# Final MoE combine moved onto the tensor engine, with the tail's buffers and stores rearranged

A Trainium2 kernel in raw Bass, reviewed for correctness before it was run.

## The reference

~~~python
import jax, jax.numpy as jnp
from jax import lax
import numpy as np
D_MODEL = 1024
BATCH = 1
SEQ = 1024
DEPTH = 1
N_HEADS = 8
HEAD_DK = 128
HEAD_DV = 128
KEY_DIM = N_HEADS * HEAD_DK
VAL_DIM = N_HEADS * HEAD_DV
QKV_CONV = 4
CHUNK = 64
SC_DIM = D_MODEL
SC_CONV = 3
N_GROUPS = 4
EXPERTS_PER_GROUP = 8
N_EXPERTS = N_GROUPS * EXPERTS_PER_GROUP
TOP_K = 2
D_EXPERT = 512
MOE_BLOCK = 128
N_MOD = 6
EPS = 1e-6
IN_WIDTHS = (2 * KEY_DIM + VAL_DIM, VAL_DIM, N_HEADS, N_HEADS, SC_DIM, SC_DIM, SC_DIM, D_MODEL, D_MODEL)
IN_TOTAL = 2 * KEY_DIM + 2 * VAL_DIM + 2 * N_HEADS + 3 * SC_DIM + 2 * D_MODEL
kernel_name = "hybrid_gdn_shortconv_hmoe_adaln"
def rmsnorm(x, g):
    xf = x.astype(jnp.float32)
    y = xf * lax.rsqrt(jnp.mean(xf * xf, axis=-1, keepdims=True) + EPS)
    return (y * g.astype(jnp.float32)).astype(x.dtype)
def l2norm(x):
    return x * lax.rsqrt(jnp.sum(x * x, axis=-1, keepdims=True) + EPS)
def causal_depthwise_conv(x, w):
    k_w, ch = w.shape
    return lax.conv_general_dilated(
        x, w[:, None, :].astype(x.dtype), window_strides=(1,), padding=((k_w - 1, 0),),
        dimension_numbers=("NWC", "WIO", "NWC"), feature_group_count=ch)
def split_cols(y):
    idx = np.cumsum(np.array(IN_WIDTHS))[:-1].tolist()
    return jnp.split(y, idx, axis=-1)
def gated_delta_rule_chunked(q, k, v, g, beta):
    bsz, t_len, h, dk = q.shape
    dv = v.shape[-1]
    n = t_len // CHUNK
    q = l2norm(q) * (dk ** -0.5)
    k = l2norm(k)
    def to_chunks(t):
        return t.reshape(bsz, n, CHUNK, h, -1).transpose(0, 3, 1, 2, 4)
    q, k, v = to_chunks(q), to_chunks(k), to_chunks(v)
    g = jnp.cumsum(g.reshape(bsz, n, CHUNK, h).transpose(0, 3, 1, 2), axis=-1)
    beta = beta.reshape(bsz, n, CHUNK, h).transpose(0, 3, 1, 2)[..., None]
    causal = jnp.tril(jnp.ones((CHUNK, CHUNK), bool))
    strict = jnp.tril(jnp.ones((CHUNK, CHUNK), bool), k=-1)
    diff = g[..., :, None] - g[..., None, :]
    decay = jnp.where(causal, jnp.exp(jnp.where(causal, diff, 0.0)), 0.0)
    k_beta = k * beta
    a = jnp.where(strict, jnp.einsum('bhnik,bhnjk->bhnij', k_beta, k) * decay, 0.0)
    eye = jnp.eye(CHUNK, dtype=a.dtype)
    t_inv = lax.linalg.triangular_solve(eye + a, jnp.broadcast_to(eye, a.shape),
                                        left_side=True, lower=True, unit_diagonal=True)
    u = jnp.einsum('bhnij,bhnjv->bhniv', t_inv, v * beta)
    w = jnp.einsum('bhnij,bhnjk->bhnik', t_inv, k_beta * jnp.exp(g)[..., None])
    intra = jnp.einsum('bhnik,bhnjk->bhnij', q, k) * decay
    q_dec = q * jnp.exp(g)[..., None]
    g_last = g[..., -1]
    k_dec = k * jnp.exp(g_last[..., None] - g)[..., None]
    def step(state, inp):
        u_n, w_n, q_n, intra_n, k_n, dec_n = inp
        v_new = u_n - jnp.einsum('bhck,bhkv->bhcv', w_n, state)
        o_n = jnp.einsum('bhck,bhkv->bhcv', q_n, state) + jnp.einsum('bhcs,bhsv->bhcv', intra_n, v_new)
        state = state * dec_n[..., None, None] + jnp.einsum('bhck,bhcv->bhkv', k_n, v_new)
        return state, o_n
    xs = tuple(jnp.moveaxis(t, 2, 0) for t in (u, w, q_dec, intra, k_dec, jnp.exp(g_last)))
    s0 = jnp.zeros((bsz, h, dk, dv), jnp.float32)
    _, o = lax.scan(step, s0, xs)
    return o.transpose(1, 0, 3, 2, 4).reshape(bsz, t_len, h, dv)
def hybrid_mixer(h, w_in, conv_qkv_w, a_log, dt_bias, onorm_g, w_proj_a, conv_sc_w, w_proj_b, w_out):
    bsz, t_len, _ = h.shape
    qkv, z, b_lg, a_lg, s_b, s_c, s_x, g_a, g_b = split_cols(h @ w_in)
    qkv = jax.nn.silu(causal_depthwise_conv(qkv, conv_qkv_w)).astype(jnp.float32)
    q, k, v = jnp.split(qkv, [KEY_DIM, 2 * KEY_DIM], axis=-1)
    q = q.reshape(bsz, t_len, N_HEADS, HEAD_DK)
    k = k.reshape(bsz, t_len, N_HEADS, HEAD_DK)
    v = v.reshape(bsz, t_len, N_HEADS, HEAD_DV)
    beta = jax.nn.sigmoid(b_lg.astype(jnp.float32))
    g = -jnp.exp(a_log.astype(jnp.float32)) * jax.nn.softplus(a_lg.astype(jnp.float32) + dt_bias.astype(jnp.float32))
    o = gated_delta_rule_chunked(q, k, v, g, beta)
    o = o * lax.rsqrt(jnp.mean(o * o, axis=-1, keepdims=True) + EPS) * onorm_g.astype(jnp.float32)
    o = o * jax.nn.silu(z.astype(jnp.float32).reshape(bsz, t_len, N_HEADS, HEAD_DV))
    y_a = o.reshape(bsz, t_len, VAL_DIM).astype(h.dtype) @ w_proj_a
    y_b = (s_b * causal_depthwise_conv(s_c * s_x, conv_sc_w)) @ w_proj_b
    merged = jax.nn.sigmoid(g_a) * y_a + jax.nn.sigmoid(g_b) * y_b
    return merged @ w_out
def hierarchical_moe(h, w_group, b_group, w_expert, b_expert, w1, w3, w2):
    bsz, t_len, d = h.shape
    tok = h.reshape(-1, d)
    m = tok.shape[0]
    g_logits = (tok @ w_group).astype(jnp.float32) + b_group.astype(jnp.float32)
    g_sel = jnp.argmax(g_logits, axis=-1)
    p_group = jnp.take_along_axis(jax.nn.softmax(g_logits, axis=-1), g_sel[:, None], axis=-1)
    e_logits = ((tok @ w_expert).astype(jnp.float32) + b_expert.astype(jnp.float32)).reshape(m, N_GROUPS, EXPERTS_PER_GROUP)
    e_logits = jnp.take_along_axis(e_logits, g_sel[:, None, None], axis=1)[:, 0]
    top_v, top_i = lax.top_k(e_logits, TOP_K)
    wts = p_group * jax.nn.softmax(top_v, axis=-1)
    flat_e = (g_sel[:, None] * EXPERTS_PER_GROUP + top_i).reshape(-1)
    n_rows = m * TOP_K
    order = jnp.argsort(flat_e)
    sorted_e = flat_e[order]
    tok_idx = order // TOP_K
    wts_sorted = wts.reshape(-1)[order]
    sizes = jnp.bincount(flat_e, length=N_EXPERTS)
    padded = ((sizes + MOE_BLOCK - 1) // MOE_BLOCK) * MOE_BLOCK
    pad_end = jnp.cumsum(padded)
    pad_start = pad_end - padded
    start = jnp.cumsum(sizes) - sizes
    dest = pad_start[sorted_e] + (jnp.arange(n_rows) - start[sorted_e])
    n_blocks = -(-n_rows // MOE_BLOCK) + N_EXPERTS
    cap = n_blocks * MOE_BLOCK
    buf_tok = jnp.full((cap,), m, jnp.int32).at[dest].set(tok_idx.astype(jnp.int32))
    buf_w = jnp.zeros((cap,), tok.dtype).at[dest].set(wts_sorted.astype(tok.dtype))
    block_expert = jnp.clip(jnp.searchsorted(pad_end, jnp.arange(n_blocks) * MOE_BLOCK, side='right'), 0, N_EXPERTS - 1)
    tok_pad = jnp.concatenate([tok, jnp.zeros((1, d), tok.dtype)], axis=0)
    xs = tok_pad[buf_tok].reshape(n_blocks, MOE_BLOCK, d)
    def expert_block(args):
        xb, e = args
        hid = jax.nn.silu(xb @ w1[e]) * (xb @ w3[e])
        return hid @ w2[e]
    ys = lax.map(expert_block, (xs, block_expert)).reshape(cap, d)
    out = jax.ops.segment_sum(ys * buf_w[:, None], buf_tok, num_segments=m + 1)[:m]
    return out.reshape(bsz, t_len, d)
def setup_inputs(seed: int = 0) -> dict:
    key = jax.random.key(seed)
    ks = jax.random.split(key, 32)
    f32 = jnp.float32
    L, D = DEPTH, D_MODEL
    def nrm(k, shape, fan_in, gain=1.0):
        return gain * (fan_in ** -0.5) * jax.random.normal(k, shape, f32)
    def gain_init(k, shape):
        return 1.0 + 0.02 * jax.random.normal(k, shape, f32)
    dt = jnp.exp(jax.random.uniform(ks[8], (L, N_HEADS), f32, float(np.log(1e-3)), float(np.log(1e-1))))
    return {
        "x": jax.random.normal(ks[0], (BATCH, SEQ, D), f32),
        "c": jax.random.normal(ks[1], (BATCH, D), f32),
        "w_ada": nrm(ks[2], (L, D, N_MOD * D), D, 0.5),
        "b_ada": 0.02 * jax.random.normal(ks[3], (L, N_MOD * D), f32),
        "norm1_g": gain_init(ks[4], (L, D)),
        "w_in": nrm(ks[5], (L, D, IN_TOTAL), D),
        "conv_qkv_w": nrm(ks[6], (L, QKV_CONV, 2 * KEY_DIM + VAL_DIM), QKV_CONV),
        "a_log": jnp.log(jax.random.uniform(ks[7], (L, N_HEADS), f32, 1.0, 16.0)),
        "dt_bias": dt + jnp.log(-jnp.expm1(-dt)),
        "onorm_g": gain_init(ks[9], (L, HEAD_DV)),
        "w_proj_a": nrm(ks[10], (L, VAL_DIM, D), VAL_DIM),
        "conv_sc_w": nrm(ks[11], (L, SC_CONV, SC_DIM), SC_CONV),
        "w_proj_b": nrm(ks[12], (L, SC_DIM, D), SC_DIM),
        "w_out": nrm(ks[13], (L, D, D), D),
        "norm2_g": gain_init(ks[14], (L, D)),
        "w_group": nrm(ks[15], (L, D, N_GROUPS), D),
        "b_group": 0.01 * jax.random.normal(ks[16], (L, N_GROUPS), f32),
        "w_expert": nrm(ks[17], (L, D, N_EXPERTS), D),
        "b_expert": 0.01 * jax.random.normal(ks[18], (L, N_EXPERTS), f32),
        "w1": nrm(ks[19], (L, N_EXPERTS, D, D_EXPERT), D),
        "w3": nrm(ks[20], (L, N_EXPERTS, D, D_EXPERT), D),
        "w2": nrm(ks[21], (L, N_EXPERTS, D_EXPERT, D), D_EXPERT),
        "normf_g": gain_init(ks[22], (D,)),
    }
def reference(x, c, w_ada, b_ada, norm1_g, w_in, conv_qkv_w, a_log, dt_bias, onorm_g, w_proj_a,
              conv_sc_w, w_proj_b, w_out, norm2_g, w_group, b_group, w_expert, b_expert, w1, w3, w2, normf_g):
    c_act = jax.nn.silu(c)
    for l in range(DEPTH):
        mod = (c_act @ w_ada[l] + b_ada[l])[:, None, :]
        sh1, sc1, gt1, sh2, sc2, gt2 = jnp.split(mod, N_MOD, axis=-1)
        h = rmsnorm(x, norm1_g[l]) * (1.0 + sc1) + sh1
        x = x + gt1 * hybrid_mixer(h, w_in[l], conv_qkv_w[l], a_log[l], dt_bias[l], onorm_g[l],
                                   w_proj_a[l], conv_sc_w[l], w_proj_b[l], w_out[l])
        h = rmsnorm(x, norm2_g[l]) * (1.0 + sc2) + sh2
        x = x + gt2 * hierarchical_moe(h, w_group[l], b_group[l], w_expert[l], b_expert[l], w1[l], w3[l], w2[l])
    return rmsnorm(x, normf_g)
_drawn_inputs = setup_inputs
def setup_inputs(seed=0):
    import zlib
    import numpy as np
    out = dict(_drawn_inputs(seed))
    spreads = {}
    factors = {'norm1_g': 5.88,
     'onorm_g': 64.0,
     'norm2_g': 27.997,
     'b_group': 64.0,
     'b_expert': 64.0,
     'normf_g': 7.878}
    for name, (base, spread) in spreads.items():
        noise = np.random.default_rng([zlib.crc32(name.encode()), seed]).standard_normal(out[name].shape)
        drawn = base * np.exp(spread * noise) if base else spread * noise
        out[name] = __import__('jax').numpy.asarray(drawn.astype(out[name].dtype))
    for name, factor in factors.items():
        out[name] = (out[name] * factor).astype(out[name].dtype)
    return out
~~~

## The kernel before

This version passed the check below.

Parts that the change does not touch are left out, as marked.

~~~python
from contextlib import ExitStack
import concourse.bass as bass
from concourse import mybir
ALU = mybir.AluOpType
ACT = mybir.ActivationFunctionType
AX = mybir.AxisListType
F32 = mybir.dt.float32
F32R = mybir.dt.float32r
I32 = mybir.dt.int32
P = 128
HALF = 512
N_MOD = 6
TOP_K = 2
CHUNK = 2048
FAR = 1048576.0
HUGE = 3e38
EPS = 1e-6
def weight_stream():
    phases = {"conv": (8, (0, 1, 2)), "gate_b": (8, (0, 1)), "head": (8, (0, 1, 2, 0, 1)), "merge": (4, (0, 1))}
    stream, base, arrivals = {}, 0, [0, 0, 0]
    for name, (iters, slots) in phases.items():
        per, tiles = len(slots), []
# ... lines 23 to 31 left out
def decoder_block(nc, x, c, w_ada, b_ada, norm1_g, w_in, conv_qkv_w, a_log, dt_bias, onorm_g, w_proj_a,
                  conv_sc_w, w_proj_b, w_out, norm2_g, w_group, b_group, w_expert, b_expert, w1, w3, w2,
                  normf_g, out):
    _, T, D = x.shape
    KD = D // P
    TT = T // P
    H = a_log.shape[1]
    QKV_TAPS = conv_qkv_w.shape[1]
    SC_TAPS = conv_sc_w.shape[1]
# ... lines 41 to 43 left out
    NG = w_group.shape[2]
    NE = w_expert.shape[2]
    F = w1.shape[3]
    FT = F // P
    MAX_OVER = TOP_K * T // P - 1
    BLOCKS = NE + MAX_OVER + 2
    SLOTS = 3
    LEVELS = [1, 2, 4, 8, 16, 32, 64]
# ... lines 52 to 58 left out
    merged_b_d = nc.dram_tensor("merged_b_d", [D, T], F32, kind="Internal").ap()
    gate_a_d = nc.dram_tensor("gate_a_d", [D, T], F32, kind="Internal").ap()
    o_hi_d = nc.dram_tensor("o_hi_d", [D, T], F32, kind="Internal").ap()
    o_lo_d = nc.dram_tensor("o_lo_d", [D, T], F32, kind="Internal").ap()
    m_hi_d = nc.dram_tensor("m_hi_d", [D, T], F32, kind="Internal").ap()
    mod_d = nc.dram_tensor("mod_d", [N_MOD * D // P, P], F32, kind="Internal").ap()
    h2_d = nc.dram_tensor("h2_d", [T, D], F32, kind="Internal").ap()
    y_d = nc.dram_tensor("y_d", [T * TOP_K, D], F32, kind="Internal").ap()
    m_lo_d = nc.dram_tensor("m_lo_d", [D, T], F32, kind="Internal").ap()
# ... lines 68 to 88 left out
    G_LOG, G_BETA, G_NBETA, G_KBG, G_KDEC, G_LAST = range(6)
# ... lines 90 to 101 left out
    END = 229376
# ... lines 103 to 108 left out
    W_HI = top[0] - SLOTS * KD * P * 4
    w_lo = at("w_lo", [P, SLOTS, KD, P], F32R)
    SCRATCH = top[0]
# ... lines 112 to 115 left out
    ADA_B = top[0]
# ... lines 117 to 142 left out
    QPAD = QKV_TAPS - 1
# ... lines 144 to 146 left out
    X = at("X", [P, TT, P])
    Y = at("Y", [P, TT, P])
    LX = at("LX", [P, TT, P])
# ... lines 150 to 156 left out
    S = at("S", [P, P])
# ... lines 158 to 191 left out
    IDS = top[0]
# ... lines 193 to 200 left out
    R_E = [P, TT, NE]
# ... lines 202 to 224 left out
    blk_one = at("blk_one", [P, TT, BLOCKS])
    blk_ids = at("blk_ids", [P, TOP_K, TT, 2, BLOCKS])
    id_f = at("id_f", [P, 2, BLOCKS])
    id_far = at("id_far", [P, 2, BLOCKS])
    assert top[0] <= END
    NRAW, NSPLIT, PER = 6, 3, 6
    top[0] = SB0 + CONST
    mw_raw = [at(f"mw_raw{n}", [P, CHUNK]) for n in range(NRAW)]
    xg = at("xg", [P, 2, D])
    y_sb = at("y_sb", [P, 2, D])
    assert top[0] <= R1
    top[0] = R1B
    xT_hi = at("xT_hi", [P, KD, P], F32R)
    xT_lo = at("xT_lo", [P, KD, P], F32R)
    hid = at("hid", [P, F])
    gate_act = at("gate_act", [P, F])
    hidT_hi = at("hidT_hi", [P, FT, P], F32R)
    hidT_lo = at("hidT_lo", [P, FT, P], F32R)
    gt2_row = at("gt2_row", [P, D])
    nf_row = at("nf_row", [P, D])
    assert top[0] <= IDS
    top[0] = R2
    mw_hi, mw_lo = [], []
    for n in range(NSPLIT):
        mw_hi.append(at(f"mw_hi{n}", [P, CHUNK], F32R))
        mw_lo.append(at(f"mw_lo{n}", [P, CHUNK], F32R))
    assert top[0] <= END
    top[0] = SB0 + CONST
    y_t = at("y_t", [P, 4, TOP_K, D])
    y_acc = at("y_acc", [P, 2, D])
    y_sq = at("y_sq", [P, D])
    res = at("res", [P, 2, D])
    stat3 = at("stat3", [P, 3, TT])
    assert top[0] <= R1
    ctx = ExitStack()
    with ctx:
        def sem(name):
            return ctx.enter_context(nc.semaphore(name))
        ps = ctx.enter_context(nc.psum_tensor("ps", [P, 8, HALF], F32))
        waits_passed = sem("waits_passed")
        params_in = sem("params_in")
        masks_done = sem("masks_done")
        pool_step = sem("pool_step")
        rows_turned = sem("rows_turned")
        cols_ready = sem("cols_ready")
        ada_in = [sem(f"ada_in{s}") for s in range(3)]
        ada_step = sem("ada_step")
        ada_used = sem("ada_used")
        mod_ready = sem("mod_ready")
        x_in = [sem(f"x_in{s}") for s in range(2)]
        x_squared = sem("x_squared")
        x_root = sem("x_root")
# ... lines 277 to 374 left out
        mw_in = [sem(f"mw_in{n}") for n in range(NRAW)]
        mw_hi_done = sem("mw_hi_done")
        mw_lo_done = sem("mw_lo_done")
        mw_used = sem("mw_used")
        tok_ready = sem("tok_ready")
        pair_ready = sem("pair_ready")
        xg_in = [sem(f"xg_in{n}") for n in range(2)]
        xT_mm = sem("xT_mm")
        xT_hi_done = sem("xT_hi_done")
        xT_lo_done = sem("xT_lo_done")
        gate_silu = sem("gate_silu")
        hid_done = sem("hid_done")
        hT_mm = sem("hT_mm")
        hT_hi_done = sem("hT_hi_done")
        hT_lo_done = sem("hT_lo_done")
        y_copied = sem("y_copied")
        y_out = [sem(f"y_out{n}") for n in range(2)]
        yg_in = [sem(f"yg_in{n}") for n in range(4)]
        y_scaled = sem("y_scaled")
        y_summed = sem("y_summed")
        acc_step = sem("acc_step")
        res_done = sem("res_done")
        res_out = [sem(f"res_out{n}") for n in range(2)]
        R_GEXP, R_EEXP, R_BOTH, R_IDS = 7, 21, 23 + TT, 79 + TT
        block = ctx.enter_context(nc.Block())
        ahead = [x_turned, h_summed, m_step, wo_lo_done, out_mm, x1_done, prod_done, mb_done,
                 q_dec_done, head_out, logits_done, h_hi_done, s_hi_done, h_lo_done, mb_out, o_copied, h2_turned,
                 sc_copied, sc_y_done, gb_sig, root_done, h2T_done, *m_out, *h2_out]
        def past(n):
            return n + 1
        def wait_from(eng, semaphore, count):
            if not isinstance(count, int) or count > 0:
                eng.wait_ge(semaphore, count)
        def chunk_arrived(eng, b6, off):
            eng.wait_ge(mw_in[off % NRAW], 16 * (b6 + off // PER + 1))
        def split_hi(act, b6, off):
            c = PER * b6 + off
            chunk_arrived(act, b6, off)
            wait_from(act, mw_used, c - NSPLIT + 1)
            act.activation(mw_hi[off % NSPLIT][:], mw_raw[off % NRAW][:], ACT.Copy).then_inc(mw_hi_done, 1)
        def split_lo(dve, b6, off):
            c = PER * b6 + off
# ... lines 417 to 454 left out
        def split_w_hi(act, phase, i, p):
            t = stream[phase]["tiles"][p]
            wait_raw(act, phase, i, p)
            act.wait_ge(proj_done, 2 * (SLOTS + w_index(phase, i, p) - t["back"] + 1))
            act.activation(w_hi[:, t["slot"]], w_raw[:, t["slot"]], ACT.Copy).then_inc(w_hi_done, 1)
        def split_w_lo(dve, phase, i, p):
            t = stream[phase]["tiles"][p]
# ... lines 462 to 486 left out
        def _(pool):
            pool.memset(ident[:], 0.0).then_inc(pool_step, 1)
            pool.memset(ones[:], 1.0).then_inc(pool_step, 1)
            pool.memset(eps_col[:], EPS).then_inc(pool_step, 1)
# ... lines 491 to 547 left out
            def scatter(b, s):
                pool.wait_ge(y_copied, b + 1)
                pool.wait_ge(pair_ready, b + 1)
                pool.sem_inc(waits_passed, 1)
                pool.indirect_dma_start(y_d, bass.IndirectOffsetOnAxis(pair_now[:, s:s + 1], axis=0), y_sb[:, s], None,
                                        bounds_check=TOP_K * T - 1, oob_is_err=False).then_inc(y_out[s], 16)
            gather(0, 0, True)
            gather(1, 1, True)
            gather(2, 0)
            with pool.Fori(0, NE // 2 - 1) as i:
                gather(2 * i + 3, 1)
                scatter(2 * i, 0)
                gather(2 * i + 4, 0)
                scatter(2 * i + 1, 1)
            scatter(NE - 2, 0)
            scatter(NE - 1, 1)
            def over_pool(b, s, j):
                gather(b + 1, 1 - s)
                scatter(b, s)
            over_blocks(pool, over_pool)
            for n in range(TT):
                pool.wait_ge(acc_step, 3 * n + 3)
                pool.tensor_tensor(y_acc[:, n % 2], y_acc[:, n % 2], x1[:, n], ALU.add).then_inc(y_summed, 1)
        N_MASKS = 1 + len(LEVELS)
        @block.sync
        def _(sp):
            row = 0
            for src in (c[0], norm1_g[0], norm2_g[0], b_ada[0], conv_sc_w[0].rearrange("t n -> (t n)"), onorm_g[0]):
                n = src.shape[0] // P
                sp.dma_start(rows_a[row:row + n, :], src.rearrange("(a b) -> a b", b=P)).then_inc(params_in, 16)
                row += n
            sp.dma_start(rows_b[:], conv_qkv_w[0].rearrange("t (a b) -> (t a) b", b=P)).then_inc(params_in, 16)
            sp.dma_start(dt_row[:, 0], a_log[0:1, :].to_broadcast([P, H])).then_inc(params_in, 16)
            sp.dma_start(dt_row[:, 1], dt_bias[0:1, :].to_broadcast([P, H])).then_inc(params_in, 16)
            sp.dma_start(w_gate[:], w_in_d[:, :, GATE0:SC0]).then_inc(params_in, 16)
            for n in range(4):
                if n == 3:
                    for t in range(2):
                        sp.dma_start(x_t[:, t], x_d[t * P:(t + 1) * P, :]).then_inc(x_in[t], 16)
                    sp.wait_ge(ada_step, 1)
                sp.dma_start(ada_chunks[n], w_ada_d[:, :, n * 4 * P:(n + 1) * 4 * P]).then_inc(ada_in[n % 3], 16)
            with sp.Fori(1, TT // 2) as i:
                for s in range(2):
                    row = sp.snap((2 * i + s) * P)
                    sp.wait_ge(x_normed, 2 * i + s - 1)
                    sp.dma_start(x_t[:, s], x_d[bass.ds(row, P), :]).then_inc(x_in[s], 16)
            with sp.Fori(0, KD) as i:
                for p, col in enumerate((SC0 + D, SC0 + 2 * D, SC0)):
                    load_w(sp, "conv", i, p, w_in_d, i * P + col)
                ada_col = sp.snap((4 + i) * 4 * P)
                sp.wait_ge(ada_used, 4 + i)
                sp.wait_ge(gates_done, 1)
# ... lines 600 to 611 left out
            def load_merge(i, p):
# ... lines 613 to 615 left out
                sp.wait_ge(m_lo_done, free)
                sp.dma_start(ga_in[:, p], gate_a_d[bass.ds(row, P), :]).then_inc(ga_arrived[p], 16)
                sp.dma_start(mb_in[:, p], merged_b_d[bass.ds(row, P), :]).then_inc(mb_arrived[p], 16)
                sp.wait_ge(wo_lo_done, past(lo_free))
                sp.sem_inc(waits_passed, 1)
                sp.dma_start(w_raw[:, 2], w_o_d[:, :, bass.ds(row, P)]).then_inc(wo_in, 16)
            with sp.Fori(0, KD // 2 - 1) as i:
                for p in range(2):
# ... lines 624 to 631 left out
            for dst, src in ((gt1_row[:], mod_row(2)), (g2_row[:], mod_row(4)), (sh2_row[:], mod_row(3)),
# ... lines 633 to 635 left out
                             (b_route[:, NG:], b_expert[0:1, :].to_broadcast([P, NE]))):
                sp.dma_start(dst, src).then_inc(rows_in, 16)
            sp.wait_ge(wo_lo_done, past(KD))
            sp.wait_ge(m_lo_done, 2 + KD)
# ... lines 640 to 642 left out
            with sp.Fori(0, TT // 2) as i:
                for s in range(2):
                    row, used = sp.snap((2 * i + s) * P), sp.snap(2 * (2 * i + s))
                    sp.wait_ge(out_mm, past(used))
                    sp.dma_start(mt_hi[:, s].bitcast(F32), m_hi_d.rearrange("(k p) t -> p k t", p=P)
                                 [:, :, bass.ds(row, P)]).then_inc(mt_in[s], 16)
                    sp.dma_start(mt_lo[:, s].bitcast(F32), m_lo_d.rearrange("(k p) t -> p k t", p=P)
                                 [:, :, bass.ds(row, P)]).then_inc(mt_in[s], 16)
                    sp.wait_ge(x1_done, past(used))
                    sp.dma_start(xr[:, s], x_d[bass.ds(row, P), :]).then_inc(xr_in[s], 16)
            sp.wait_ge(out_mm, past(2 + 2 * TT))
            for off in range(4):
# ... lines 655 to 661 left out
            sp.wait_ge(ids_ready, 1)
            for n in range(2):
                sp.wait_ge(h2_out[n], past(16 * TT // 2))
            sp.dma_start(gt2_row[:], mod_row(5)).then_inc(rows_in, 16)
            sp.dma_start(nf_row[:], normf_g.rearrange("(o n) -> o n", o=1).to_broadcast([P, D])).then_inc(rows_in, 16)
            with sp.Fori(1, NE - 1) as b:
                load_block(b, sp.snap(b + 1))
            for n in range(4, 6):
                load_chunk(sp, NE - 1, NE - 1, n, n)
            def over_load(b, s, j):
                e = sp.value_load(over[0:1, bass.ds(j + 1, 1)], min_val=0, max_val=NE - 1)
                for n in range(6):
                    load_chunk(sp, e, b, n, n)
            count = over_blocks(sp, over_load)
            for s in range(2):
                sp.wait_ge(y_out[s], 16 * (NE // 2) + 16 * ((count + 1 - s) // 2))
            sp.wait_ge(xT_mm, 2 * NE + 2 + 2 * count)
            for n in range(TT):
                if n >= 4:
                    sp.wait_ge(acc_step, 3 * (n - 4) + 2)
                sp.dma_start(y_t[:, n % 4].rearrange("p k d -> p (k d)"),
                             y_d[TOP_K * n * P:TOP_K * (n + 1) * P, :].rearrange("(p k) d -> p (k d)", k=TOP_K))\
                    .then_inc(yg_in[n % 4], 16)
            with sp.Fori(0, TT // 2) as i:
                for s in range(2):
                    row, want = sp.snap((2 * i + s) * P), sp.snap(2 * i + s + 1)
                    sp.wait_ge(res_done, want)
                    sp.dma_start(out[0, bass.ds(row, P), :], res[:, s]).then_inc(res_out[s], 16)
            for s in range(2):
                sp.wait_ge(res_out[s], 16 * TT // 2)
        @block.scalar
        def _(act):
            act.wait_ge(rows_turned, 1)
            act.activation(params[:], ps[:, 0, 0:97], ACT.Copy).then_inc(cols_ready, 1)
            act.activation(conv_w[:].rearrange("p t k h -> p (t k h)"), ps[:, 1, 0:96], ACT.Copy)\
               .then_inc(cols_ready, 1)
            act.activation(c_act[:], ps[:, 0, 0:KD], ACT.Silu).then_inc(cols_ready, 1)
            act.wait_ge(params_in, 16 * 10)
            act.activation(w_gate_hi[:], w_gate[:], ACT.Copy).then_inc(gate_w_split, 1)
            def x_stats(i, s):
                col = bass.ds(2 * i + s, 1)
                act.wait_ge(x_in[s], 16 * i + 16)
                act.activation(x_sq[:], x_t[:, s], ACT.Square, accum_out=ssq[:, 0, col]).then_inc(x_squared, 1)
                act.wait_ge(x_mean, 2 * i + s + 1)
                act.activation(ssq[:, 1, col], ssq[:, 2, col], ACT.Sqrt).then_inc(x_root, 1)
            def h_high(i, s):
                act.wait_ge(h_summed, past(8 * (2 * i + s) + 8))
                act.activation(h_hi[:, :, bass.ds((2 * i + s) * P, P)], h_tmp[:], ACT.Copy).then_inc(h_hi_done, 1)
            x_stats(0, 0)
            with act.Fori(0, TT // 2 - 1) as i:
# ... lines 712 to 723 left out
            act.wait_ge(gate_raw, 2)
            act.activation(gtmp[:, 0], graw[:, 0], ACT.Exp, scale=-1.0).then_inc(gate_exp, 1)
            act.activation(dt_row[:, 0], dt_row[:, 0], ACT.Exp).then_inc(gate_exp, 1)
            act.wait_ge(gate_step, 1)
            act.activation(gtmp[:, 2], gtmp[:, 1], ACT.Exp, scale=-1.0).then_inc(gate_exp, 1)
            act.wait_ge(gate_exp, 3)
            act.activation(gtmp[:, 2], gtmp[:, 2], ACT.Ln, bias=1.0).then_inc(gate_exp, 1)
# ... lines 731 to 734 left out
            with act.Fori(0, KD) as i:
                split_w_hi(act, "conv", i, 1)
                act.wait_ge(prod_done, past(2 * i))
                for n in range(2):
                    act.wait_ge(proj_done, group("conv", i, 0, n))
                    act.activation(sc_sb[:, n * HALF:(n + 1) * HALF], ps[:, n], ACT.Copy).then_inc(sc_copied, 1)
                split_w_hi(act, "conv", i, 2)
                split_w_hi(act, *next_tile("conv", i, 2))
# ... lines 743 to 745 left out
            act.wait_ge(rows_turned, 2)
            act.activation(mod_rows[:], ps[0:N_MOD * KD, 7, 0:P], ACT.Copy).then_inc(cols_ready, 1)
            act.wait_ge(cols_ready, 4)
            act.dma_start(mod_d, mod_rows[:]).then_inc(mod_out, 16)
            with act.Fori(0, KD) as i:
                split_w_hi(act, "gate_b", i, 1)
                act.wait_ge(mb_done, past(2 * i))
                for n in range(2):
                    act.wait_ge(proj_done, group("gate_b", i, 0, n))
                    act.activation(sc_sb[:, n * HALF:(n + 1) * HALF], ps[:, n], ACT.Sigmoid).then_inc(gb_sig, 1)
                split_w_hi(act, *next_tile("gate_b", i, 1))
                act.wait_ge(mb_done, past(2 * i + 2))
# ... lines 758 to 760 left out
            with act.Fori(0, H) as h:
# ... lines 762 to 767 left out
                def log_sums(n, banks, dst):
                    for half in range(2):
                        act.wait_ge(norm_mm, 6 * h + 2 * n + half + 1)
                        act.activation(dst[:, half * HALF:(half + 1) * HALF], ps[:, banks + half], ACT.Ln,
                                       bias=eps_col[:], scale=(1.0 / P if n == 2 else 1.0)).then_inc(root_done, 1)
                def inverse_root(dst):
                    act.activation(dst, dst, ACT.Exp, scale=-0.5).then_inc(inv_root, 1)
                evac_conv(0, 0)
                split_w_hi(act, "head", h, 2)
# ... lines 777 to 780 left out
                lx_flat = LX[:].rearrange("p t i -> p (t i)")
                act.activation(lx_flat, qk[:, 0], ACT.Square).then_inc(squared, 1)
                act.wait_ge(hconv_step, 16 * h + 8)
                act.activation(qk[:, 1], qk[:, 1], ACT.Silu).then_inc(silu_done, 1)
                act.wait_ge(silu_done, 3 * h + 2)
                act.activation(kk_decay[:].rearrange("p t i -> p (t i)"), qk[:, 1], ACT.Square).then_inc(squared, 1)
                split_w_hi(act, "head", h, 3)
                act.wait_ge(q_dec_done, past(h))
# ... lines 789 to 800 left out
                for t in range(TT):
# ... lines 802 to 805 left out
                    act.activation(k_bg[:, t], ps[:, 4 + t // 4, (t % 4) * P:(t % 4 + 1) * P], ACT.Copy,
                                   scale=hgate[:, G_KBG, t:t + 1]).then_inc(k_bg_done, 1)
                act.wait_ge(hconv_step, 16 * h + 16)
                act.activation(vv[:], vv[:], ACT.Silu).then_inc(silu_done, 1)
                for t in range(TT):
                    if t % 4 == 0:
                        act.wait_ge(vt_mm, 2 * h + t // 4 + 1)
                    act.activation(v_beta[:, t], ps[:, 4 + t // 4, (t % 4) * P:(t % 4 + 1) * P], ACT.Copy,
                                   scale=hgate[:, G_BETA, t:t + 1]).then_inc(v_beta_done, 1)
                for n in range(2):
                    act.wait_ge(w_mm, 2 * h + n + 1)
                    act.activation(w_neg[:, 4 * n:4 * n + 4].rearrange("p t i -> p (t i)"), ps[:, 6 + n], ACT.Copy,
                                   scale=-1.0).then_inc(w_neg_done, 1)
                act.wait_ge(head_out, past(48 * h))
                for t in range(TT):
                    act.wait_ge(vn_mm, TT * h + t + 1)
                    act.activation(v_new[:, t % 2], ps[:, 2, 0:P], ACT.Copy).then_inc(vn_done, 1)
                    act.wait_ge(o_mm, TT * h + t + 1)
                    act.activation(o_raw[:, t * P:(t + 1) * P], ps[:, 3 + t % 2, 0:P], ACT.Copy)\
# ... lines 825 to 832 left out
                act.wait_ge(o_copied, past(TT * h + TT))
                act.activation(lx_flat, o_raw[:], ACT.Square).then_inc(squared, 1)
                act.wait_ge(bank_free, 2 + 10 * h + 10)
                act.dma_start(gate_a_d[bass.ds(h * P, P), :], gate_a[:]).then_inc(head_out, 16)
# ... lines 837 to 839 left out
                act.wait_ge(o_step, 2 * h + 2)
                act.activation(o_hi[:], o_raw[:], ACT.Copy).then_inc(o_hi_done, 1)
                act.wait_ge(o_hi_done, 2 * h + 1)
                act.dma_start(o_hi_d[bass.ds(h * P, P), :], o_hi[:].bitcast(F32)).then_inc(head_out, 16)
                act.wait_ge(o_hi_done, 2 * h + 2)
                act.dma_start(o_lo_d[bass.ds(h * P, P), :], o_lo[:].bitcast(F32)).then_inc(head_out, 16)
            def merge_hi(i, last):
                for p in range(2):
# ... lines 848 to 855 left out
                    act.wait_ge(m_out[p], past(32 * i))
                    act.activation(m_hi[:, p], ga_in[:, p], ACT.Copy).then_inc(m_hi_done, 1)
                    act.wait_ge(m_hi_done, 2 * i + p + 1)
                    act.dma_start(m_hi_d[bass.ds((2 * i + p) * P, P), :], m_hi[:, p].bitcast(F32))\
# ... lines 860 to 866 left out
            merge_hi(KD // 2 - 1, True)
            act.wait_ge(rows_in, 16 * 7)
            with act.Fori(0, TT // 2) as i:
                for s in range(2):
                    n = 2 * i + s
                    act.wait_ge(x1_done, past(2 + 2 * n + 2))
                    act.activation(sq2[:], x1[:, bass.ds(n, 1)].rearrange("p o d -> p (o d)"), ACT.Square,
                                   accum_out=stat2[:, 0, bass.ds(n, 1)]).then_inc(x1_squared, 1)
                    act.wait_ge(x1_mean, n + 1)
                    act.activation(stat2[:, 1, bass.ds(n, 1)], stat2[:, 2, bass.ds(n, 1)], ACT.Sqrt)\
                       .then_inc(x1_root, 1)
                    act.wait_ge(h2_done, n + 1)
                    act.dma_start(h2_d[bass.ds(n * P, P), :], h2[:, s]).then_inc(h2_out[s], 16)
                    act.wait_ge(logits_done, past(n))
                    for half in range(2):
                        act.wait_ge(h2_turned, past(2 + 2 * n + half + 1))
                        act.activation(h2T[:, s, 4 * half:4 * half + 4].rearrange("p k t -> p (k t)"),
                                       ps[:, 4 + half], ACT.Copy).then_inc(h2T_done, 1)
            act.wait_ge(r_step, R_GEXP)
            act.activation(g_exp[:], g_cand[:], ACT.Exp).then_inc(r_exp, 1)
# ... lines 887 to 890 left out
            def turned_hi(b):
                for half in range(2):
                    act.wait_ge(xT_mm, 2 * b + half + 1)
                    act.activation(xT_hi[:, 4 * half:4 * half + 4].rearrange("p k t -> p (k t)"), ps[:, half],
                                   ACT.Copy).then_inc(xT_hi_done, 1)
            def silu(b, used):
                act.wait_ge(mw_used, used)
                wait_from(act, hid_done, b)
                act.activation(gate_act[:], ps[:, 2], ACT.Silu).then_inc(gate_silu, 1)
            def hidden_hi(b):
                act.wait_ge(hT_mm, b + 1)
                act.activation(hidT_hi[:].rearrange("p f t -> p (f t)"), ps[:, 4], ACT.Copy).then_inc(hT_hi_done, 1)
            def copy_y(s, before, used):
                act.wait_ge(mw_used, used)
                wait_from(act, y_out[s], 16 * before)
                act.activation(y_sb[:, s], ps[:, 5:7].rearrange("p a d -> p (a d)"), ACT.Copy).then_inc(y_copied, 1)
            def block_act(b, y_s=None, y_before=0):
                split_hi(act, b, 4)
# ... lines 909 to 925 left out
                block_act(2 * i + 1, 0, i)
                block_act(2 * i + 2, 1, i)
            split_hi(act, NE - 1, 4)
            turned_hi(NE)
            split_hi(act, NE - 1, 5)
            copy_y(0, NE // 2 - 1, PER * NE - 2)
            hidden_hi(NE - 1)
            copy_y(1, NE // 2 - 1, PER * NE)
            def over_act(b, s, j):
                for off in range(4):
                    split_hi(act, b, off)
                silu(b, PER * b + 2)
                split_hi(act, b, 4)
                turned_hi(b + 1)
                split_hi(act, b, 5)
                hidden_hi(b)
                copy_y(s, (b - s) // 2, PER * b + 6)
            over_blocks(act, over_act)
            act.wait_ge(rows_in, 16 * 9)
            for n in range(TT + 1):
                if n < TT:
                    act.wait_ge(yg_in[n % 4], 16 * (n // 4) + 16)
                    act.activation(y_t[:, n % 4, 0], y_t[:, n % 4, 0], ACT.Copy,
                                   scale=wts[:, 0, n:n + 1]).then_inc(y_scaled, 1)
                if n >= 1:
                    m = n - 1
                    act.wait_ge(y_summed, m + 1)
                    act.activation(y_sq[:], y_acc[:, m % 2], ACT.Square, accum_out=stat3[:, 0, m:m + 1])\
                       .then_inc(x1_squared, 1)
                    act.wait_ge(x1_mean, TT + m + 1)
                    act.activation(stat3[:, 1, m:m + 1], stat3[:, 2, m:m + 1], ACT.Sqrt).then_inc(x1_root, 1)
        @block.vector
        def _(dve):
            def ada_sum(buf, chunk):
                for k in range(KD):
                    if k == 0:
                        ins = dve.tensor_scalar(buf[:, 0], buf[:, 0], c_act[:, 0:1], None, ALU.mult)
                    else:
                        dve.wait_ge(ada_step, KD * chunk + k)
                        ins = dve.scalar_tensor_tensor(out=buf[:, 0], in0=buf[:, k], scalar=c_act[:, k:k + 1],
                                                       in1=buf[:, 0], op0=ALU.mult, op1=ALU.add)
                    ins.then_inc(ada_step, 1)
            dve.wait_ge(cols_ready, 3)
            for n in range(4):
                dve.wait_ge(ada_in[n % 3], 16 * (n // 3 + 1))
                ada_sum(ada_chunks[n], n)
            dve.wait_ge(cols_ready, 2)
            dve.wait_ge(ada_used, 4)
            flat = mod[:].rearrange("p a k -> p (a k)")
# ... lines 975 to 1047 left out
            CS = TT
            taps = [params[:, 9 * KD + t * KD:9 * KD + (t + 1) * KD] for t in range(SC_TAPS)]
            with dve.Fori(0, KD) as i:
                split_w_lo(dve, "conv", i, 1)
                split_w_lo(dve, "conv", i, 2)
                for n in range(2):
# ... lines 1054 to 1056 left out
                    dve.tensor_tensor(prod[:, SC_TAPS - 1 + n * HALF:SC_TAPS - 1 + (n + 1) * HALF], ps[:, 2 + n],
                                      sc_sb[:, cols], ALU.mult).then_inc(prod_done, 1)
                dve.wait_ge(prod_done, past(2 * i + 2))
                dve.tensor_scalar(sc_acc[:], prod[:, 0:T], taps[0][:, bass.ds(i, 1)], None, ALU.mult)\
# ... lines 1061 to 1070 left out
                for n in range(2):
                    cols = slice(n * HALF, (n + 1) * HALF)
                    dve.wait_ge(proj_done, group("conv", i, 2, n))
                    dve.tensor_tensor(sc_y[:, cols], ps[:, 4 + n], sc_acc[:, cols], ALU.mult).then_inc(sc_y_done, 1)
                dve.wait_ge(s_hi_done, past(i + 1))
                dve.wait_ge(sc_y_done, past(2 * i + 2))
# ... lines 1077 to 1085 left out
            with dve.Fori(0, KD) as i:
# ... lines 1087 to 1089 left out
                for n in range(2):
                    cols = slice(n * HALF, (n + 1) * HALF)
                    dve.wait_ge(gb_sig, past(2 * i + n + 1))
                    dve.wait_ge(proj_done, group("gate_b", i, 1, n))
                    dve.tensor_tensor(sc_y[:, cols], ps[:, 2 + n], sc_sb[:, cols], ALU.mult).then_inc(mb_done, 1)
            split_w_lo(dve, "head", 0, 1)
            dve.wait_ge(mb_out, past(16 * KD))
            dve.memset(conv_in[:, :, 0:QPAD], 0.0)
            with dve.Fori(0, H) as h:
# ... lines 1099 to 1154 left out
                NL = len(LEVELS)
# ... lines 1156 to 1222 left out
            merge_lo(KD // 2 - 1, True)
            dve.wait_ge(rows_in, 16 * 7)
            with dve.Fori(0, TT // 2) as i:
                for s in range(2):
# ... lines 1227 to 1234 left out
                    for half in range(2):
                        cols = slice(half * HALF, (half + 1) * HALF)
                        dve.wait_ge(x1_scaled, 2 * n + half + 1)
                        dve.tensor_tensor(tile[:, cols], tile[:, cols], xr[:, s, cols], ALU.add).then_inc(x1_done, 1)
                    col = bass.ds(n, 1)
                    dve.wait_ge(x1_squared, n + 1)
                    dve.tensor_scalar(stat2[:, 2, col], stat2[:, 0, col], 1.0 / D, EPS, ALU.mult, ALU.add)\
                       .then_inc(x1_mean, 1)
                    dve.wait_ge(x1_root, n + 1)
                    dve.reciprocal(stat2[:, 2, col], stat2[:, 1, col]).then_inc(x1_inv, 1)
                    dve.wait_ge(x1_inv, n + 1)
# ... lines 1246 to 1276 left out
            S_ = [r_small[:, n] for n in range(16)]
# ... lines 1278 to 1404 left out
            gated(NE - 1, PER * (NE - 1) + 2)
            split_lo(dve, NE - 1, 5)
            next_pairs(NE - 1, 1, NE // 2 - 1)
            hidden_lo(NE - 1)
            def over_dve(b, s, j):
                next_tokens(b + 1, 1 - s, (b + s) // 2)
                for off in range(5):
                    split_lo(dve, b, off)
                gated(b, PER * b + 4)
                turned_lo(b + 1)
                split_lo(dve, b, 5)
                next_pairs(b, s, (b - s) // 2)
                hidden_lo(b)
            over_blocks(dve, over_dve)
            dve.wait_ge(rows_in, 16 * 9)
            for n in range(TT + 1):
                if n < TT:
                    s = n % 2
                    dve.wait_ge(yg_in[n % 4], 16 * (n // 4) + 16)
                    if n >= 2:
                        dve.wait_ge(res_done, n - 1)
                    dve.wait_ge(y_scaled, n + 1)
                    dve.scalar_tensor_tensor(out=y_acc[:, s], in0=y_t[:, n % 4, 1], scalar=wts[:, 1, n:n + 1],
                                             in1=y_t[:, n % 4, 0], op0=ALU.mult, op1=ALU.add)\
                        .then_inc(acc_step, 2)
                    dve.wait_ge(acc_step, 3 * n + 2)
                    dve.tensor_tensor(y_acc[:, s], y_acc[:, s], gt2_row[:], ALU.mult).then_inc(acc_step, 1)
                if n >= 1:
                    m = n - 1
                    dve.wait_ge(x1_squared, TT + m + 1)
                    dve.tensor_scalar(stat3[:, 2, m:m + 1], stat3[:, 0, m:m + 1], 1.0 / D, EPS, ALU.mult, ALU.add)\
                       .then_inc(x1_mean, 1)
                    dve.wait_ge(x1_root, TT + m + 1)
                    dve.reciprocal(stat3[:, 2, m:m + 1], stat3[:, 1, m:m + 1]).then_inc(x1_inv, 1)
                    dve.wait_ge(x1_inv, TT + m + 1)
                    if m >= 2:
                        dve.wait_ge(res_out[m % 2], 16 * (m // 2))
                    dve.scalar_tensor_tensor(out=res[:, m % 2], in0=y_acc[:, m % 2], scalar=stat3[:, 2, m:m + 1],
                                             in1=nf_row[:], op0=ALU.mult, op1=ALU.mult).then_inc(res_done, 1)
        @block.tensor
        def _(pe):
            for semaphore in ahead:
                pe.sem_inc(semaphore, 1)
            pe.sem_inc(proj_done, 2 * SLOTS)
            pe.sem_inc(w_hi_done, SLOTS)
# ... lines 1450 to 1456 left out
            pe.wait_ge(params_in, 16 * 10)
            pe.transpose(ps[:, 0, 0:97], rows_a[:], ident[0:97, 0:97])
            pe.transpose(ps[:, 1, 0:96], rows_b[:], ident[0:96, 0:96]).then_inc(rows_turned, 1)
            pe.wait_ge(cols_ready, 3)
            def ada_chunk(buf, chunk):
# ... lines 1462 to 1522 left out
            NL = len(LEVELS)
# ... lines 1524 to 1672 left out
            project_out(0, 0)
            pe.wait_ge(rows_in, 16 * 7)
            with pe.Fori(0, TT // 2 - 1) as i:
                project_out(2 * i + 1, 1)
# ... lines 1677 to 1730 left out
            def down(b, b6, off):
                pe.wait_ge(hT_lo_done, b + 1)
                wait_from(pe, y_copied, b)
                for part in range(2):
                    pe.wait_ge(mw_lo_done, PER * b6 + off + part + 1)
                    hi, lo = mw_hi[(off + part) % NSPLIT], mw_lo[(off + part) % NSPLIT]
                    for f in range(2):
                        for half in range(2):
                            cols = slice(f * D + half * HALF, f * D + (half + 1) * HALF)
                            for n in range(3):
                                lhs = hidT_lo if n == 0 else hidT_hi
                                rhs = lo if n == 1 else hi
                                last = pe.matmul(ps[:, 5 + half], lhs[:, 2 * part + f], rhs[:, cols],
                                                 start=(part == 0 and f == 0 and n == 0),
                                                 stop=(part == 1 and f == 1 and n == 2))
# ... lines 1746 to 1751 left out
                down(b, b, 8)
            turn_rows(0, 0, 1)
            gate_up(0, 2, 0, 0)
            gate_up(0, 3, 0, 2)
            turn_rows(1, 1, 1)
            block_pe(0, 0, 0)
            with pe.Fori(0, NE // 2 - 1) as i:
                block_pe(2 * i + 1, 1, i)
                block_pe(2 * i + 2, 0, i + 1)
            turn_hidden(NE - 1)
            down(NE - 1, NE - 1, 4)
            def over_pe(b, s, j):
                gate_up(b, 2, b, 0)
                gate_up(b, 3, b, 2)
                turn_rows(b + 1, 1 - s, (b + s) // 2 + 1)
                turn_hidden(b)
                down(b, b, 4)
            over_blocks(pe, over_pe)
_INS = ['x', 'c', 'w_ada', 'b_ada', 'norm1_g', 'w_in', 'conv_qkv_w', 'a_log', 'dt_bias', 'onorm_g', 'w_proj_a',
        'conv_sc_w', 'w_proj_b', 'w_out', 'norm2_g', 'w_group', 'b_group', 'w_expert', 'b_expert', 'w1', 'w3', 'w2',
        'normf_g']
_OUTS = [((1, 1024, 1024), 'float32')]
def kernel(**inputs):
    import numpy as _np
    import concourse.bacc as _bacc
    from concourse import mybir as _mybir
    from concourse.bass_utils import run_bass_kernel_spmd as _run
    nc = _bacc.Bacc("TRN2", target_bir_lowering=False, num_devices=1)
    arrays, args = {}, []
    for name in _INS:
        a = _np.ascontiguousarray(inputs[name])
        arrays[f"in_{name}_dram"] = a
        args.append(nc.dram_tensor(f"in_{name}_dram", a.shape, _mybir.dt.from_np(a.dtype), kind="ExternalInput").ap())
    for i, (shape, dtype) in enumerate(_OUTS):
        dt = _mybir.dt.from_np(_np.dtype(dtype))
        args.append(nc.dram_tensor(f"out_{i}_dram", shape, dt, kind="ExternalOutput").ap())
    decoder_block(nc, *args)
# ... lines 1789 to 1792 left out
~~~

## The change

The closing stage weights each token's two expert rows, sums them, applies the gt2 gate and the residual, and normalises. The change builds diagonal weight matrices from `ident` and `wts`, so that two accumulating matmuls per half do the weighting and the sum in PSUM. VectorE then only multiplies by `gt2_row` and adds `x1`. All eight row tiles of `y_t` get their own place so that their loads can be issued at once, and the output stores move to the scalar engine's queue.

~~~diff
--- before.py
+++ after.py
@@ -249,14 +249,17 @@
         mw_hi.append(at(f"mw_hi{n}", [P, CHUNK], F32R))
         mw_lo.append(at(f"mw_lo{n}", [P, CHUNK], F32R))
     assert top[0] <= END
     top[0] = SB0 + CONST
-    y_t = at("y_t", [P, 4, TOP_K, D])
+    y_t = at("y_t", [P, TT, TOP_K, D])
+    assert top[0] <= R1
+    top[0] = R2
+    turn_w = at("turn_w", [P, TOP_K, TT, P])
     y_acc = at("y_acc", [P, 2, D])
     y_sq = at("y_sq", [P, D])
     res = at("res", [P, 2, D])
     stat3 = at("stat3", [P, 3, TT])
-    assert top[0] <= R1
+    assert top[0] <= END
     ctx = ExitStack()
     with ctx:
         def sem(name):
             return ctx.enter_context(nc.semaphore(name))
@@ -389,9 +392,9 @@
         hT_lo_done = sem("hT_lo_done")
         y_copied = sem("y_copied")
         y_out = [sem(f"y_out{n}") for n in range(2)]
         yg_in = [sem(f"yg_in{n}") for n in range(4)]
-        y_scaled = sem("y_scaled")
+        w_turned = sem("w_turned")
         y_summed = sem("y_summed")
         acc_step = sem("acc_step")
         res_done = sem("res_done")
         res_out = [sem(f"res_out{n}") for n in range(2)]
@@ -564,11 +567,8 @@
             def over_pool(b, s, j):
                 gather(b + 1, 1 - s)
                 scatter(b, s)
             over_blocks(pool, over_pool)
-            for n in range(TT):
-                pool.wait_ge(acc_step, 3 * n + 3)
-                pool.tensor_tensor(y_acc[:, n % 2], y_acc[:, n % 2], x1[:, n], ALU.add).then_inc(y_summed, 1)
         N_MASKS = 1 + len(LEVELS)
         @block.sync
         def _(sp):
             row = 0
@@ -676,18 +676,11 @@
             for s in range(2):
                 sp.wait_ge(y_out[s], 16 * (NE // 2) + 16 * ((count + 1 - s) // 2))
             sp.wait_ge(xT_mm, 2 * NE + 2 + 2 * count)
             for n in range(TT):
-                if n >= 4:
-                    sp.wait_ge(acc_step, 3 * (n - 4) + 2)
-                sp.dma_start(y_t[:, n % 4].rearrange("p k d -> p (k d)"),
+                sp.dma_start(y_t[:, n].rearrange("p k d -> p (k d)"),
                              y_d[TOP_K * n * P:TOP_K * (n + 1) * P, :].rearrange("(p k) d -> p (k d)", k=TOP_K))\
                     .then_inc(yg_in[n % 4], 16)
-            with sp.Fori(0, TT // 2) as i:
-                for s in range(2):
-                    row, want = sp.snap((2 * i + s) * P), sp.snap(2 * i + s + 1)
-                    sp.wait_ge(res_done, want)
-                    sp.dma_start(out[0, bass.ds(row, P), :], res[:, s]).then_inc(res_out[s], 16)
             for s in range(2):
                 sp.wait_ge(res_out[s], 16 * TT // 2)
         @block.scalar
         def _(act):
@@ -940,21 +933,23 @@
                 split_hi(act, b, 5)
                 hidden_hi(b)
                 copy_y(s, (b - s) // 2, PER * b + 6)
             over_blocks(act, over_act)
-            act.wait_ge(rows_in, 16 * 9)
-            for n in range(TT + 1):
-                if n < TT:
-                    act.wait_ge(yg_in[n % 4], 16 * (n // 4) + 16)
-                    act.activation(y_t[:, n % 4, 0], y_t[:, n % 4, 0], ACT.Copy,
-                                   scale=wts[:, 0, n:n + 1]).then_inc(y_scaled, 1)
+            for n in range(TT):
+                for k in range(TOP_K):
+                    act.activation(turn_w[:, k, n], ident[:], ACT.Copy, scale=wts[:, k, n:n + 1]).then_inc(w_turned, 1)
+            def store(n):
+                act.wait_ge(res_done, n + 1)
+                act.dma_start(out[0, n * P:(n + 1) * P, :], res[:, n % 2]).then_inc(res_out[n % 2], 16)
+            for n in range(TT):
+                act.wait_ge(acc_step, 2 * n + 2)
+                act.activation(y_sq[:], y_acc[:, n % 2], ACT.Square, accum_out=stat3[:, 0, n:n + 1])\
+                   .then_inc(x1_squared, 1)
                 if n >= 1:
-                    m = n - 1
-                    act.wait_ge(y_summed, m + 1)
-                    act.activation(y_sq[:], y_acc[:, m % 2], ACT.Square, accum_out=stat3[:, 0, m:m + 1])\
-                       .then_inc(x1_squared, 1)
-                    act.wait_ge(x1_mean, TT + m + 1)
-                    act.activation(stat3[:, 1, m:m + 1], stat3[:, 2, m:m + 1], ACT.Sqrt).then_inc(x1_root, 1)
+                    store(n - 1)
+                act.wait_ge(x1_mean, TT + n + 1)
+                act.activation(stat3[:, 1, n:n + 1], stat3[:, 2, n:n + 1], ACT.Sqrt).then_inc(x1_root, 1)
+            store(TT - 1)
         @block.vector
         def _(dve):
             def ada_sum(buf, chunk):
                 for k in range(KD):
@@ -1419,17 +1414,16 @@
             dve.wait_ge(rows_in, 16 * 9)
             for n in range(TT + 1):
                 if n < TT:
                     s = n % 2
-                    dve.wait_ge(yg_in[n % 4], 16 * (n // 4) + 16)
                     if n >= 2:
                         dve.wait_ge(res_done, n - 1)
-                    dve.wait_ge(y_scaled, n + 1)
-                    dve.scalar_tensor_tensor(out=y_acc[:, s], in0=y_t[:, n % 4, 1], scalar=wts[:, 1, n:n + 1],
-                                             in1=y_t[:, n % 4, 0], op0=ALU.mult, op1=ALU.add)\
-                        .then_inc(acc_step, 2)
-                    dve.wait_ge(acc_step, 3 * n + 2)
-                    dve.tensor_tensor(y_acc[:, s], y_acc[:, s], gt2_row[:], ALU.mult).then_inc(acc_step, 1)
+                        dve.wait_ge(x1_squared, TT + n - 1)
+                    dve.wait_ge(y_summed, n + 1)
+                    dve.tensor_tensor(y_acc[:, s], ps[:, 2 * (n % 4):2 * (n % 4) + 2].rearrange("p b d -> p (b d)"),
+                                      gt2_row[:], ALU.mult).then_inc(acc_step, 1)
+                    dve.wait_ge(acc_step, 2 * n + 1)
+                    dve.tensor_tensor(y_acc[:, s], y_acc[:, s], x1[:, n], ALU.add).then_inc(acc_step, 1)
                 if n >= 1:
                     m = n - 1
                     dve.wait_ge(x1_squared, TT + m + 1)
                     dve.tensor_scalar(stat3[:, 2, m:m + 1], stat3[:, 0, m:m + 1], 1.0 / D, EPS, ALU.mult, ALU.add)\
@@ -1766,8 +1760,19 @@
                 turn_rows(b + 1, 1 - s, (b + s) // 2 + 1)
                 turn_hidden(b)
                 down(b, b, 4)
             over_blocks(pe, over_pe)
+            for n in range(TT):
+                pe.wait_ge(w_turned, TOP_K * (n + 1))
+                pe.wait_ge(yg_in[n % 4], 16 * (n // 4) + 16)
+                if n >= 4:
+                    pe.wait_ge(acc_step, 2 * (n - 4) + 1)
+                for half in range(2):
+                    cols = slice(half * HALF, (half + 1) * HALF)
+                    for k in range(TOP_K):
+                        last = pe.matmul(ps[:, 2 * (n % 4) + half], turn_w[:, k, n], y_t[:, n, k, cols],
+                                         start=(k == 0), stop=(k == TOP_K - 1))
+                last.then_inc(y_summed, 1)
 _INS = ['x', 'c', 'w_ada', 'b_ada', 'norm1_g', 'w_in', 'conv_qkv_w', 'a_log', 'dt_bias', 'onorm_g', 'w_proj_a',
         'conv_sc_w', 'w_proj_b', 'w_out', 'norm2_g', 'w_group', 'b_group', 'w_expert', 'b_expert', 'w1', 'w3', 'w2',
         'normf_g']
 _OUTS = [((1, 1024, 1024), 'float32')]
~~~

## The check

The check is the build for the chip, then a run in the instruction-level simulator with its race detector on. The run must end, and the outputs must be finite and agree with the reference within bounds. The ways it can end:

A. it passes
B. a data race: two accesses to the same memory (SBUF, PSUM or DRAM) that nothing orders, a PSUM bank conflict among them
C. a semaphore race: a wait that different increments can meet, or an increment or clear that is not ordered with a wait and can change what the wait sees
D. deadlock or hang: instructions wait on each other for ever, whether the build finds the cycle, the simulator stops, or the run times out
E. NaN or inf turns up in an output or on the way
F. wrong values: finite, but they differ from the reference by more than the check allows
G. a read of memory that was never written or still holds another tile's data, or an access out of bounds
H. the build refuses the kernel: no space, an operand or instruction that the hardware rules do not allow, or a check of the builder such as low-precision accumulation
I. the chip stops the program with an error

## The review, before the run

**Least trusted: the `yg_in` semaphores.** `y_t` grows from 4 to `TT` = 8 slots, and the gate `if n >= 4: sp.wait_ge(acc_step, 3 * (n - 4) + 2)` is removed. SP now issues eight loads back to back, but still with `.then_inc(yg_in[n % 4], 16)` on four semaphores.

Loads 0 and 4 both feed `yg_in[0]`, and nothing orders them. The same holds for 1 and 5, 2 and 6, and 3 and 7.

PE waits `pe.wait_ge(yg_in[n % 4], 16 * (n // 4) + 16)`, which is 16 for n = 0. A load's 16 is made of +1s from separate DMA engines. The Trainium skill's DMA page says completion is not FIFO per issuing engine, and that two in-flight DMAs sharing a semaphore can fill each other's count. Eleven increments from load 0 and five from load 4 meet the wait while part of `y_t[:, 0]` is still missing.

The waits for n = 4..7 ask for 32, the full total, so they are sound. The waits for n = 0..3 are ambiguous.

In the old code, load n+4 followed `acc_step` of n, which followed the wait on load n. The visible code elsewhere keeps that rule: `ada_in[0]` is reused only after `sp.wait_ge(ada_step, 1)`, and `params_in` is waited at its whole total of 160.

**SBUF reuse under `y_t`.** 8·2·1024·4 B is 64 KiB, exactly `mw_raw` (48) + `xg` (8) + `y_sb` (8), so the R1 assert holds.
- SP waits both `y_out` totals, which frees `y_sb` and completes `y_d`.
- It waits `xT_mm` for all NE+1+count transposes, which frees `xg`.
- `mw_raw` readers are covered through `mw_lo_done`, `mw_used`, `y_copied` and `y_out`.

**SBUF reuse at R2.**
- `turn_w` (8 KiB) lies on `mw_hi[0]`. ACT's last `copy_y` waits `mw_used` at the full count, so the PE reads are over, and so are the DVE `split_lo` reads before them.
- `y_acc`, `y_sq`, `res` and `stat3` end near 28 KiB of the 48 KiB. Their first writes follow `y_summed` or `acc_step`.

**PSUM.** Tile n uses banks 2(n%4) and 2(n%4)+1.
- ACT's earlier bank reads precede `w_turned` in program order.
- DVE's reads of banks 0–4 precede `hT_lo_done`, which `down` waits on.
- Reuse of tile n-4's banks at tile n waits `acc_step` 2(n-4)+1, the increment of the very DVE op that reads the banks.
- Each half is its own bank and its own start/stop group.

**Counts.**
- `acc_step` is +1 twice per tile. The waits at 2n+1 (DVE) and 2n+2 (ACT) match.
- `w_turned` reaches 16, and PE waits 2(n+1).
- `y_summed` is +1 per tile.
- `x1_squared`, `x1_mean` and `x1_root` continue from TT.

**Buffer reuse in the tail.**
- `y_acc[s]` is rewritten after `res_done` n-1 and `x1_squared` TT+n-1, which cover both readers of tile n-2.
- `res[m % 2]` is rewritten after `res_out` 16·(m//2). This also keeps one store in flight per `res_out` semaphore. SP's final 64 equals four stores each.

**Deadlock.** In ACT trip n, `store(n-1)` needs `res_done` n, which needs `x1_root` TT+n, set in trip n-1. The `x1_mean` TT+n+1 wait needs DVE trip n+1, whose inputs are already available. The chain advances.

**Values.** `ident` scaled per partition gives diag(w), and diag(w).T @ y is w·y per row. `y_t[p, n, k]` is pair row 2(nP+p)+k, matching `wts[:, k, n]`. Both operands are F32, N is 512, and DVE takes only one PSUM input. ACT's use of `wts` is ordered through the MoE loop's DVE → PE → ACT chain.

Only the shared arrival semaphores remain open. If the simulator treated one queue's loads as ordered, the kernel would pass.

Chances: A 0.14, B 0.05, C 0.75, D 0.01, E 0.01, F 0.01, G 0.01, H 0.02, I 0.00.

Forecast: C

## The result

The version failed with a semaphore race.

~~~text
SemaphoreRace: PE (I-6404) waits for semaphore $246 yg_in0 >= 16, which can be met by SP (I-972) (incremented it to 16) and also by SP (I-976) (incremented it to 32): on hardware the wait may pass after either.
~~~

## The repair

A later version passed the same check. Against the failing version:

~~~diff
--- before.py
+++ after.py
@@ -671,18 +671,20 @@
             def over_load(b, s, j):
                 e = sp.value_load(over[0:1, bass.ds(j + 1, 1)], min_val=0, max_val=NE - 1)
                 for n in range(6):
                     load_chunk(sp, e, b, n, n)
             count = over_blocks(sp, over_load)
             for s in range(2):
                 sp.wait_ge(y_out[s], 16 * (NE // 2) + 16 * ((count + 1 - s) // 2))
             sp.wait_ge(xT_mm, 2 * NE + 2 + 2 * count)
             for n in range(TT):
+                if n >= 4:
+                    sp.wait_ge(yg_in[n % 4], 16)
                 sp.dma_start(y_t[:, n].rearrange("p k d -> p (k d)"),
                              y_d[TOP_K * n * P:TOP_K * (n + 1) * P, :].rearrange("(p k) d -> p (k d)", k=TOP_K))\
                     .then_inc(yg_in[n % 4], 16)
             for s in range(2):
                 sp.wait_ge(res_out[s], 16 * TT // 2)
         @block.scalar
         def _(act):
             act.wait_ge(rows_turned, 1)
             act.activation(params[:], ps[:, 0, 0:97], ACT.Copy).then_inc(cols_ready, 1)
~~~

## Why

SP's tail loop became eight loads with no wait between them:

`sp.dma_start(y_t[:, n].rearrange("p k d -> p (k d)"),` … `.then_inc(yg_in[n % 4], 16)`

Giving `y_t` `TT` = 8 slots means that no load overwrites another's bytes. The semaphore list stayed at four: `yg_in = [sem(f"yg_in{n}") for n in range(4)]`. For `yg_in0`, n % 4 is 0 at n = 0 and n = 4, so those two loads add 16 each and the total is 32.

PE's first wait on it, at n = 0, is `pe.wait_ge(yg_in[n % 4], 16 * (n // 4) + 16)`, which is 16. Load 4 is issued without regard to whether load 0 has landed. The 16 can therefore be made of load 0's increments, of load 4's, or of some of each. The tool says this of PE's wait: "can be met by SP (I-972) (incremented it to 16) and also by SP (I-976) (incremented it to 32)". The two SP numbers lie four apart, which fits loads 0 and 4 issued in a row. `yg_in1` to `yg_in3` have the same pattern with n = 1/5, 2/6 and 3/7; the message names only `yg_in0`.

The earlier version was safe because of a line whose evident purpose was slot reuse: `sp.wait_ge(acc_step, 3 * (n - 4) + 2)`. That count came from VectorE work which itself followed the `yg_in` wait for tile n-4. Load n therefore could not start before load n-4 had been seen complete. Once the slots were separate the buffer no longer needed the line, but the semaphore still did.

The repair puts back only that order:

`if n >= 4:`
`    sp.wait_ge(yg_in[n % 4], 16)`

At that point only load n-4 has been issued on the semaphore, so 16 can mean nothing else. Load n adds its 16 only afterwards. If PE reaches its wait late and finds a value above 16, load n-4 has landed all the same. For n = 4 to 7 PE waits for 32, which is the whole total.

This is a cure and not a silencing, because the second load really is held back. It waits for load n-4 to arrive, not for PE or VectorE to use it, so the separate slots still let a load start before the tile four back has been used.

The printed repair changes nothing else. The diagonal matmuls, the PSUM banks, `turn_w`, the new `acc_step` and `w_turned` counts and the stores from the scalar engine stand unchanged in a version that passed, so they have nothing to do with this failure. Eight semaphores, one per load, would also separate the arrivals (not run), if four more can be had: `yg_in0` is already $246, the code creates nine more semaphores after it, and a NeuronCore has 256.

The evidence does not settle whether the failing version's numbers would have come out wrong in the simulator, nor what the added waits cost in time.

## On a chip

It could do harm on a chip: PE could pass `yg_in0 >= 16` while part of `y_t[:, 0]` still holds old `mw_raw` bytes, and multiply those into the result. The Trainium skill's DMA page says that two loads in flight on one semaphore can fill each other's count, and reports stale partitions seen that way on trn2. No chip run of this kernel is shown.

## The review in hindsight

The forecast was right, in letter and in place. The deciding step was "Loads 0 and 4 both feed `yg_in[0]`, and nothing orders them", set against PE's wait of 16 at n = 0. The review also saw what had kept the old code safe: load n+4 followed `acc_step` of n, which followed the wait on load n.

Its closing reservation, that the kernel would pass if the simulator took one queue's loads as ordered, is answered by the message: two loads from SP count as separate increments that can meet the wait. The parts it called safe stand unchanged in the version that passed, so no real flaw shows.

## What to carry to other kernels

When a buffer gains slots and a reuse wait is dropped, check what else that wait ordered: here it also kept two loads from being in flight on one semaphore. Count the semaphores as well as the slots, and for each wait below a semaphore's final total ask whether a later load can add to it before the earlier one has landed. The Trainium skill's DMA page asks for one semaphore per in-flight slot; waiting for the earlier arrival before issuing the next load on that semaphore passed the check here.
